# Two transformer blocks: FFN, gated recurrence, cross-attention, rotary attention, pooling

A Trainium2 kernel in Tile, and a series of changes to it. Each change is traced through the code, then its result is given.

Activations are kept as row tiles `Y[t]` and as transposed blocks split into a high and a low part, `Xh` and `Xl`, so that `mm3` builds an accurate product from three matmuls. `Stream` queues weight blocks in the order of use, loads them into three `raw` slots, and `prep_to` splits each half into two pages of the 30-slot `pg` pool; `next` and `take` hand them out in queue order. Matmul results land in eight one-bank PSUM tiles and are evacuated by the scalar and vector engines into pages, temporaries, `Y[t]`, or back into `Xh` and `Xl`. In the second block the generators `u_tiles` and `pools` are advanced step by step before and between attention steps, and `rows_out` projects the attention and pooling outputs into `Y`. Tile derives the waits from the coded order of accesses to each tile.

## The inputs

The reference program's inputs, by name, type and shape:

~~~text
x: float32 [1, 512, 1024]
mem: float32 [1, 256, 1024]
ffn1_w_gate: float32 [1, 1024, 2816]
ffn1_w_up: float32 [1, 1024, 2816]
ffn1_w_down: float32 [1, 2816, 1024]
ln1_g: float32 [1, 1024]
ln1_b: float32 [1, 1024]
w_in: float32 [1, 1024, 3072]
hg_lb_logits: float32 [2, 4, 128]
hg_norm_g: float32 [1, 128]
sg_ln_g: float32 [1, 4, 128]
sg_ln_b: float32 [1, 4, 128]
sg_w_s: float32 [1, 4, 128, 128]
sg_b_s: float32 [1, 4, 128]
w_out: float32 [1, 1024, 1024]
ln2_g: float32 [1, 1024]
ln2_b: float32 [1, 1024]
mem_ln_g: float32 [1, 1024]
mem_ln_b: float32 [1, 1024]
xa_w_q: float32 [1, 1024, 1024]
xa_w_k: float32 [1, 1024, 1024]
xa_w_v: float32 [1, 1024, 1024]
xa_w_o: float32 [1, 1024, 1024]
ln3_g: float32 [1, 1024]
ln3_b: float32 [1, 1024]
ffn2_w_gate: float32 [1, 1024, 2816]
ffn2_w_up: float32 [1, 1024, 2816]
ffn2_w_down: float32 [1, 2816, 1024]
ln4_g: float32 [1, 1024]
ln4_b: float32 [1, 1024]
norm1_g_2: float32 [1, 1024]
w_in_2: float32 [1, 1024, 1280]
q_norm_g_2: float32 [1, 64]
k_norm_g_2: float32 [1, 64]
pool_w_2: float32 [1, 4, 128, 128]
pool_b_2: float32 [1, 4, 128]
pool_scale_2: float32 [1, 512]
w_out_2: float32 [1, 1024, 1024]
norm2_g_2: float32 [1, 1024]
w_gate_2: float32 [1, 1024, 2816]
w_up_2: float32 [1, 1024, 2816]
w_down_2: float32 [1, 2816, 1024]
~~~

## The kernel

This version passes the check below. Parts that the changes do not touch are left out, as marked.

~~~python
from contextlib import ExitStack
import concourse.bass as bass
import concourse.tile as tile
from concourse import mybir
from concourse._compat import with_exitstack
F32 = mybir.dt.float32
F32R = mybir.dt.float32r
U8 = mybir.dt.uint8
AF = mybir.ActivationFunctionType
ALU = mybir.AluOpType
AX = mybir.AxisListType
D = 1024
T = 512
NT = 4
KD = 8
DFF = 2816
NJ = DFF // 128
ALPHA = 2.0 ** 0.25
LN_EPS = 1e-5
RMS_EPS = 1e-6
AHEAD = 3
RAW = 3
LEVELS = (1, 2, 4, 8, 16, 32, 64)
POOL_W = (2, 4, 8, 16)
class Stream:
    def __init__(self, nc, raw_p, pg):
        self.nc, self.raw_p, self.pg = nc, raw_p, pg
        self.blocks = []
        self.left = []
        self.halves = []
        self.raw = {}
        self.loaded = self.done = self.pos = self.live = 0
        self.tiles = {}
    def cols(self, w, c0):
        b = len(self.blocks)
        src = w[:, c0:c0 + 256].rearrange("(k p) c -> p k c", p=128)
        self.blocks.append(([8, 256], [(slice(0, 128), src)]))
        self.left.append(2)
        return [(b, [8, 128], lambda r, i=i: r[:, :, 128 * i:128 * i + 128]) for i in range(2)]
    def rows(self, srcs, nk, ncol):
        b = len(self.blocks)
        self.blocks.append(([nk, ncol], srcs))
        h = 1024 // ncol
        self.left.append(nk // h)
        return [(b, [h, ncol], lambda r, i=i: r[:, h * i:h * i + h, :]) for i in range(nk // h)]
    def rows_of(self, w, r0, nk, c0, ncol):
        src = w[r0:r0 + 128 * nk, c0:c0 + ncol].rearrange("(k p) c -> p k c", p=128)
        return self.rows([(slice(0, 128), src)], nk, ncol)
    def vecs(self, *rows):
        self.blocks.append(([len(rows), D], list(rows)))
        self.left.append(1)
        return len(self.blocks) - 1
    def special(self, load):
        self.blocks.append(([2, D], load))
        self.left.append(1)
        return len(self.blocks) - 1
    def add(self, halves):
        self.halves.extend(halves)
    def load(self, upto=RAW):
        while self.live < upto and self.loaded < len(self.blocks):
            shape, srcs = self.blocks[self.loaded]
            r = self.raw_p.tile([128] + shape, F32, tag="raw", name="raw")
            if callable(srcs):
                srcs(r)
                srcs = []
            for i, src in enumerate(srcs):
                if isinstance(src, tuple):
                    self.nc.sync.dma_start(out=r[src[0]], in_=src[1])
                else:
                    self.nc.sync.dma_start(out=r[:, i, :], in_=src.to_broadcast([128, D]))
            self.raw[self.loaded] = r
            self.loaded += 1
            self.live += 1
    def get(self, b):
        return self.raw[b]
    def free(self, b):
        self.left[b] -= 1
        if self.left[b] == 0:
            self.live -= 1
            del self.raw[b]
            self.load()
    def prep_to(self, i):
        nc = self.nc
        while self.done <= min(i, len(self.halves) - 1):
            b, shape, view = self.halves[self.done]
            r = view(self.raw[b])
            hi = self.pg.tile([128] + shape, F32R, tag="pg", name="whi")
            lo = self.pg.tile([128] + shape, F32R, tag="pg", name="wlo")
# ... lines 89 to 93 left out
    def one(self):
        if self.done - self.pos < 4:
            self.prep_to(self.done)
    def take(self):
        self.prep_to(self.pos)
        self.pos += 1
        return self.tiles.pop(self.pos - 1)
    def next(self):
        self.prep_to(self.pos + AHEAD)
        return self.take()
@with_exitstack
def fused_kernel(ctx, tc, a, out, stop=99):
    nc = tc.nc
    V, A, G, PE = nc.vector, nc.scalar, nc.gpsimd, nc.tensor
    ctx.enter_context(tc.manual_schedule())
    const = ctx.enter_context(tc.tile_pool(name="const", bufs=1))
    raw_p = ctx.enter_context(tc.tile_pool(name="raw", bufs=RAW))
    pg = ctx.enter_context(tc.tile_pool(name="pg", bufs=30))
    tmp = ctx.enter_context(tc.tile_pool(name="tmp", bufs=2))
    sm = ctx.enter_context(tc.tile_pool(name="sm", bufs=9))
    psp = ctx.enter_context(tc.tile_pool(name="psp", bufs=8, space=bass.MemoryType.PSUM))
    def PS():
        return psp.tile([128, 512], F32, tag="ps", name="ps")
    def page(shape, name, dt=F32):
        return pg.tile([128] + list(shape), dt, tag="pg", name=name)
    def small(n, name):
        return sm.tile([128, n], F32, tag="sm" if n < 9 else "smw", name=name)
    def q4(p):
        return p.rearrange("p (a b) -> p a b", a=4)
    def ts(t, n=128):
        return slice(t * n, t * n + n)
    S = Stream(nc, raw_p, pg)
    vec = {}
    def s_ffn(g, u, d, name=None, *vs, early=None, first=False):
        for b in range(NJ // 2):
            if b == 1 and early:
                early()
            hg, hu = S.cols(g, 256 * b), S.cols(u, 256 * b)
            S.add([hg[0], hg[1], hu[0], hu[1]] if first and b == 0 else [hg[0], hu[0], hg[1], hu[1]])
        for n in range(2):
            for j in range(0, NJ, 4):
                S.add(S.rows_of(d, 128 * j, min(4, NJ - j), 512 * n, 512))
                if n == 1 and j == 8 and name:
                    vec[name] = [S.vecs(*v) for v in vs]
    def s_out(part, name=None, *vs):
        for n in range(2):
            for i in range(2):
                S.add(part(n, i))
            if n == 0 and name:
                vec[name] = [S.vecs(*v) for v in vs]
    W1 = {n: a[n][0] for n in a if len(a[n].shape) == 3}
    vr = lambda n: a[n][0:1, :]
    def s_vecs(name, *v):
        vec[name] = [S.vecs(*v)]
    s_ffn(W1["ffn1_w_gate"], W1["ffn1_w_up"], W1["ffn1_w_down"], first=True)
    w_in = W1["w_in"]
    for c in (512, 0, 768, 256):
# ... lines 151 to 161 left out
    for n in range(2):
        for r in (0, 512):
            S.add(S.rows_of(W1["xa_w_v"], r, 4, 512 * n, 512))
    s_out(lambda n, i: S.rows_of(W1["w_out"], (512, 0)[i], 4, 512 * n, 512))
    for c in range(0, D, 256):
        S.add(S.cols(W1["xa_w_q"], c))
        if c == 256:
            s_vecs("ln2", vr("ln2_g"), vr("ln2_b"))
    s_out(lambda n, i: S.rows_of(W1["xa_w_o"], 512 * i, 4, 512 * n, 512))
    s_ffn(W1["ffn2_w_gate"], W1["ffn2_w_up"], W1["ffn2_w_down"], "ln4",
          (vr("ln4_g"), vr("ln4_b")), early=lambda: s_vecs("ln3", vr("ln3_g"), vr("ln3_b")))
    w_in2 = W1["w_in_2"]
    S.add(S.rows_of(w_in2, 0, 8, 512, 256))
    for r in (0, 512):
        S.add(S.rows_of(w_in2, r, 4, 0, 512))
    def load_rot(r):
        for i, n in enumerate(("q_norm_g_2", "k_norm_g_2")):
            nc.sync.dma_start(out=r[:, 0, ts(i, 512)].rearrange("p (t c) -> p t c", t=4),
                              in_=a["c_rope"].rearrange("(t p) s d -> p t (s d)", p=128))
            g = r[:, 1, ts(i)]
            nc.sync.dma_start(out=g[:, 0:64], in_=vr(n).to_broadcast([128, 64]))
            for b in range(4):
                nc.sync.dma_start(out=g[:, 64 + 16 * b:80 + 16 * b],
                                  in_=vr(n)[:, ts(b ^ 1, 16)].to_broadcast([128, 16]))
        nc.sync.dma_start(out=q4(r[:, 1, 256:768]), in_=a["pool_w_2"][0].rearrange("g c d -> c g d"))
        nc.sync.dma_start(out=r[:, 1, 768:832],
                          in_=a["c_edge"].rearrange("(o g) e -> o (g e)", o=1).to_broadcast([128, 64]))
    vec["rot"] = S.special(load_rot)
    for c in (768, 1024):
        S.add(S.cols(w_in2, c))
    w_out2 = W1["w_out_2"]
    def part_out2(n, i):
        c = slice(512 * n, 512 * n + 512)
        if i == 1:
            return S.rows_of(w_out2, 512, 4, 512 * n, 512)
        srcs = [(slice(64 * s, 64 * s + 64),
                 w_out2[256 * s:256 * s + 256, c].rearrange("(i p) c -> p i c", p=64)) for s in range(2)]
        return S.rows(srcs, 4, 512)
    s_out(part_out2)
    s_ffn(W1["w_gate_2"], W1["w_up_2"], W1["w_down_2"])
    ident = const.tile([128, 128], F32, name="ident")
    masks = const.tile([128, 5, 128], U8, name="masks")
    nhalf = const.tile([128, 16], F32, name="nhalf")
    cols_in = const.tile([80, 128], F32, name="cols_in")
    colv = const.tile([128, 80], F32, name="colv")
    lbt = const.tile([128, 2, 4], F32, name="lbt")
    Xh = const.tile([128, KD, T], F32R, name="Xh")
    Xl = const.tile([128, KD, T], F32R, name="Xl")
    Y = [const.tile([128, D], F32, name=f"y{t}") for t in range(NT)]
    nc.sync.dma_start(out=ident, in_=a["c_ident"])
    for t in range(NT):
        nc.sync.dma_start(out=Y[t], in_=a["x"][0, ts(t), :])
        if t == 1:
            S.load(1)
    S.load()
    mf = page([5, 128], "mf")
    nc.sync.dma_start(out=mf, in_=a["c_masks"])
    nc.sync.dma_start(out=cols_in[0:8, :], in_=a["hg_lb_logits"].rearrange("l h d -> (l h) d"))
    nc.sync.dma_start(out=cols_in[8:12, :], in_=a["pool_b_2"][0])
    nc.sync.dma_start(out=cols_in[12:16, :], in_=a["pool_scale_2"].rearrange("o (g c) -> (o g) c", g=4))
    for i, n in enumerate(("norm1_g_2", "norm2_g_2", "ln1_g", "ln1_b", "ln2_g", "ln2_b", "ln3_g", "ln3_b")):
        nc.sync.dma_start(out=cols_in[16 + 8 * i:24 + 8 * i, :], in_=a[n].rearrange("o (k p) -> (o k) p", p=128))
    V.memset(nhalf, -0.5)
    def mm(ps, l, r, start, stop_):
        PE.matmul(ps, lhsT=l, rhs=r, start=start, stop=stop_)
    def mm3(ps, l, r, start, stop_):
        mm(ps, l[0], r[0], start, False)
        mm(ps, l[0], r[1], False, False)
        mm(ps, l[1], r[0], False, stop_)
    def split(hi, lo, src):
        A.activation(out=hi, in_=src, func=AF.Copy)
        V.tensor_tensor(out=lo, in0=src, in1=hi.bitcast(F32), op=ALU.subtract)
    def rsqrt(out_, in_, scale, eps, n):
        V.tensor_scalar(out=out_, in0=in_, scalar1=scale, scalar2=eps, op0=ALU.mult, op1=ALU.add)
        G.tensor_tensor(out=out_, in0=out_, in1=nhalf[:, :n], op=ALU.pow)
    def to_x(src, t):
        for c in range(2):
            p = q4(PS())
            for i in range(4):
                PE.transpose(p[:, i, :], src[c][:, ts(i)], ident)
            split(Xh[:, 4 * c:4 * c + 4, ts(t)], Xl[:, 4 * c:4 * c + 4, ts(t)], p)
    def to_x_affine(src, t, g0, b0=None):
        for c in range(2):
# ... lines 245 to 247 left out
            y = q4(tmp.tile([128, 512], F32, tag="aff", name="aff"))
            for i in range(4):
                g = colv[:, g0 + 4 * c + i:g0 + 4 * c + i + 1]
                if b0 is None:
                    A.activation(out=y[:, i, :], in_=p[:, i, :], func=AF.Copy, scale=g)
                else:
                    A.activation(out=y[:, i, :], in_=p[:, i, :], func=AF.Identity, scale=g,
                                 bias=colv[:, b0 + 4 * c + i:b0 + 4 * c + i + 1])
            hi, lo = Xh[:, 4 * c:4 * c + 4, ts(t)], Xl[:, 4 * c:4 * c + 4, ts(t)]
            V.tensor_copy(out=hi, in_=y)
            V.tensor_tensor(out=lo, in0=y, in1=hi.bitcast(F32), op=ALU.subtract)
    def halves(y):
        return [y[:, ts(i, 512)] for i in range(2)]
    def xk(k):
        return Xh[:, k, :], Xl[:, k, :]
    def sub(p, s):
        return p[0][:, s], p[1][:, s]
    def proj_t(w, ps, s=slice(0, T)):
        for k in range(KD):
            mm3(ps[:, s], (w[0][:, k, :], w[1][:, k, :]), sub(xk(k), s), k == 0, k == KD - 1)
    pend = []
    def start4(first=False):
# ... lines 270 to 289 left out
        for i in range(4):
            proj_t(ws[i], ps[i], slice(256, 512))
            S.one()
            yield ps[i]
    def rows_out(klist, lhs, combine, post, hook=None, lag=1, late=0):
        nh = len(klist) // 2
        for n in range(2):
            ps = [PS() for _ in range(NT)]
            tm = 4 if n else 0
            for i in range(nh - tm):
                if hook:
                    hook(n, i)
                w = S.next()
                for j in range(2):
                    l = lhs(klist[2 * i + j])
                    for t in range(NT):
                        mm3(ps[t], sub(l, ts(t)), (w[0][:, j, :], w[1][:, j, :]),
                            i + j == 0, n == 0 and i == nh - 1 and j == 1)
            if n == 0:
                S.prep_to(S.pos + 1)
                for t in range(NT):
                    combine(t, 0, ps[t])
                continue
            S.prep_to(S.pos + 3)
            ws = [S.take() for _ in range(4)]
            for t in range(NT):
                for i in range(nh - 4, nh):
                    w = ws[i - nh + 4]
                    for j in range(2):
                        mm3(ps[t], sub(lhs(klist[2 * i + j]), ts(t)), (w[0][:, j, :], w[1][:, j, :]),
                            i + j == 0, i == nh - 1 and j == 1)
                    if t == NT - 1 and i < nh - 2:
                        S.one()
                if t == NT - 1 and late:
                    pend.pop(0)()
                    S.prep_to(S.pos + late - 1)
                combine(t, 1, ps[t])
                then = post(t)
                if t >= lag and not (t == NT - 1 and late):
                    pend.pop(0)()
                if then:
                    then()
                if nh == 4:
                    S.one()
            for _ in range(4):
                S.one()
    stat = {}
    def ln_combine(c):
        def f(t, n, ps):
            if n == 0:
                stat[t] = small(12, "st")
            ysl = Y[t][:, ts(n, 512)]
            V.scalar_tensor_tensor(out=ysl, in0=ps, scalar=c, in1=ysl, op0=ALU.mult, op1=ALU.add)
            V.bn_stats(out=stat[t][:, 6 * n:6 * n + 6], in_=ysl)
        return f
    def ln_a(y, st, eps, g):
        mv = small(2, "mv")
        rs = small(1, "rs")
        V.bn_aggr(out=mv, in_=st)
        rsqrt(rs, mv[:, 1:2], 1.0, eps, 1)
        V.scalar_tensor_tensor(out=y, in0=y, scalar=mv[:, 0:1], in1=g, op0=ALU.subtract, op1=ALU.mult)
        return rs
    def ln_b(y, rs, b):
        V.scalar_tensor_tensor(out=y, in0=y, scalar=rs, in1=b, op0=ALU.mult, op1=ALU.add)
    def ln_apply(y, st, eps, g, b):
        ln_b(y, ln_a(y, st, eps, g), b)
    lazy = []
    def ln_post(name, g0):
        def rows(t):
            gb = S.get(vec[name][0])
            V.tensor_tensor(out=Y[t], in0=Y[t], in1=gb[:, 0, :], op=ALU.mult)
            V.tensor_tensor(out=Y[t], in0=Y[t], in1=gb[:, 1, :], op=ALU.add)
            if t == NT - 1:
                S.free(vec[name][0])
        def f(t):
            mv, rs, nb = small(2, "mv"), small(1, "rs"), small(1, "nb")
            V.bn_aggr(out=mv, in_=stat[t])
            rsqrt(rs, mv[:, 1:2], 1.0, LN_EPS / ALPHA ** 2, 1)
            V.scalar_tensor_tensor(out=nb, in0=mv[:, 0:1], scalar=-1.0, in1=rs, op0=ALU.mult, op1=ALU.mult)
            pend.append(lambda: to_x_affine(halves(Y[t]), t, g0, g0 + 8))
            lazy.append(lambda: rows(t))
            return lambda: A.activation(out=Y[t], in_=Y[t], func=AF.Identity, scale=rs, bias=nb)
        return f
    def idle(n=1):
        for _ in range(n):
            if lazy:
                lazy.pop(0)()
    class Rms:
        def __init__(self, t, g0):
            self.t, self.g0 = t, g0
            self.h = [tmp.tile([128, 512], F32, tag=n, name="rmsh") for n in ("sil", "h")]
            self.ss = small(2, "rss")
            for i in range(2):
                A.activation(out=self.h[i], in_=Y[t][:, ts(i, 512)], func=AF.Square, accum_out=self.ss[:, i:i + 1])
        def scale(self):
            ss = self.ss
            V.tensor_tensor(out=ss[:, 0:1], in0=ss[:, 0:1], in1=ss[:, 1:2], op=ALU.add)
            rsqrt(ss[:, 0:1], ss[:, 0:1], 1.0 / D, RMS_EPS, 1)
        def apply(self):
            for i in range(2):
                A.activation(out=self.h[i], in_=Y[self.t][:, ts(i, 512)], func=AF.Copy, scale=self.ss[:, 0:1])
            pend.append(lambda: to_x_affine(self.h, self.t, self.g0))
    def finish():
        while pend:
            pend.pop(0)()
        idle(4)
        for t in range(NT):
            nc.sync.dma_start(out=out[0, ts(t), :], in_=Y[t])
    def ffn(combine, post, lag=1, late=0, first=False):
        hh, hl = {}, {}
        def evac(j, pg_, pu):
            sl = tmp.tile([128, T], F32, tag="sil", name="sil")
            h = tmp.tile([128, T], F32, tag="h", name="h")
# ... lines 403 to 406 left out
            V.tensor_tensor(out=h, in0=sl, in1=pu, op=ALU.mult)
            split(hh[j // 2][:, j % 2, :], hl[j // 2][:, j % 2, :], h)
        ps = list(start4(first))
        if first:
            ps[1], ps[2] = ps[2], ps[1]
# ... lines 412 to 414 left out
        for j in range(2, NJ):
            idle()
            p2 = []
            for _ in range(2):
                w = S.next()
                p = PS()
                proj_t(w, p)
                p2.append(p)
            evac(j, *p2)
        rows_out(list(range(NJ)), lambda k: (hh[k // 2][:, k % 2, :], hl[k // 2][:, k % 2, :]), combine, post,
                 lag=lag, late=late)
    def vectors():
        G.tensor_copy(out=masks, in_=mf)
        p = PS()
        PE.transpose(p[:, 0:80], cols_in, ident[0:80, 0:80])
# ... lines 430 to 438 left out
        V.tensor_scalar(out=lbt[:, 1, :], in0=lbt[:, 0, :], scalar1=-1.0, scalar2=1.0, op0=ALU.mult, op1=ALU.add)
    for t in range(NT):
        if t < 2:
            to_x(halves(Y[t]), t)
        else:
            pend.append(lambda t=t: to_x(halves(Y[t]), t))
    ffn(ln_combine(0.5 / ALPHA), ln_post("ln1", 32), first=True)
    if stop == 1:
        return finish()
# ... lines 448 to 450 left out
    def memory_norm(m):
# ... lines 452 to 459 left out
        return y
    def memory_to_x(m, y):
        for c in range(2):
            p = q4(PS())
            for i in range(4):
                PE.transpose(p[:, i, :], y[:, ts(4 * c + i)], ident)
            split(mh[c][:, :, ts(m)], ml[c][:, :, ts(m)], p)
    hc = [page([2, 512], f"hc{i}") for i in range(2)]
    for dst, src in ((hc[0][:, 0, :], a["sg_ln_g"].rearrange("o g c -> o (g c)")),
                     (hc[0][:, 1, :], a["sg_ln_b"].rearrange("o g c -> o (g c)")),
                     (hc[1][:, 0, :], a["sg_b_s"].rearrange("o g c -> o (g c)"))):
        nc.scalar.dma_start(out=dst, in_=src.to_broadcast([128, 512]))
    nc.scalar.dma_start(out=hc[1][:, 1, 0:128], in_=vr("hg_norm_g").to_broadcast([128, 128]))
    wsn = tmp.tile([128, 512], F32, tag="sil", name="wsn")
    nc.scalar.dma_start(out=q4(wsn), in_=a["sg_w_s"][0].rearrange("g t s -> t g s"))
    lng, lnb, bs = hc[0][:, 0, :], hc[0][:, 1, :], q4(hc[1][:, 0, :])
    hgg = hc[1][:, 1, 0:128]
    G.affine_select(out=q4(wsn), in_=q4(wsn), pattern=[[0, 4], [-1, 128]], compare_op=ALU.is_ge, fill=0.0,
                    base=0, channel_multiplier=1)
    Pp, Up, kp, qp, scT = ([None, None] for _ in range(5))
    ivn, sgn, vn, uT = ([None, None] for _ in range(4))
    v4 = lambda x, n, h: x.rearrange("p a b -> p (a b)").rearrange("p (n s h) -> p n s h", s=2, h=h)
    def gram0(i):
        for s in range(2):
            p = q4(PS())
            for t in range(NT):
                mm(p[:, t, :], kp[i][:, s, ts(t)], qp[i][:, s, ts(t)], True, True)
            V.copy_predicated(out=q4(scT[i][:, s, :]), mask=masks[:, 0:1, :].to_broadcast([128, 4, 128]), data=p)
    def gram(i, l, x):
        h = LEVELS[l]
        m = masks[:, 1 + l // 2, ts(l % 2, 64)].rearrange("p (o n h) -> p o n h", o=1, h=h)
        p = PS()
        for s in range(2):
            for t in range(NT):
                right = x[:, s, ts(t)].rearrange("p (n s h) -> p n s h", s=2, h=h)[:, :, 1, :]
                mm(p[:, ts(4 * s + t, 64)], x[:, s, ts(t)], right, True, True)
        for s in range(2):
            o = scT[i][:, s, :].rearrange("p (t n s h) -> p t n s h", t=4, s=2, h=h)[:, :, :, 1, :]
            V.copy_predicated(out=o, mask=m.to_broadcast([128, 4, 64 // h, h]),
                              data=p[:, ts(s, 256)].rearrange("p (t n h) -> p t n h", t=4, h=h))
    def level(i, l):
        h = LEVELS[l]
        n = 512 // h
        qk = page([2, T], "qk")
        qv, kv, pv, uv, xv = (v4(x, n, h) for x in (qp[i], kp[i], Pp[i], Up[i], qk))
        end = lambda s: pv[:, :, s, h - 1:h].to_broadcast([128, n, h])
        V.tensor_tensor(out=xv[:, :, 1, :], in0=qv[:, :, 1, :], in1=pv[:, :, 1, :], op=ALU.mult)
        if h == 1:
            V.tensor_copy(out=xv[:, :, 0, :], in_=kv[:, :, 0, :])
            V.tensor_copy(out=uv[:, :, 0, :], in_=pv[:, :, 1, :])
        else:
            V.tensor_tensor(out=xv[:, :, 0, :], in0=kv[:, :, 0, :], in1=uv[:, :, 0, :], op=ALU.mult)
            V.tensor_tensor(out=uv[:, :, 0, :], in0=uv[:, :, 0, :], in1=end(1), op=ALU.mult)
        V.tensor_tensor(out=pv[:, :, 1, :], in0=pv[:, :, 1, :], in1=end(0), op=ALU.mult)
        return qk
    pe_end = const.tile([128, 4, NT], F32, name="pe_end")
    def hg_jobs(i):
        qk = {}
        def first():
            gram0(i)
            qk[0] = level(i, 0)
        def mid(l):
            def f():
                x = qk.pop(l - 1)
                gram(i, l - 1, x)
                qk[l] = level(i, l)
            return f
        def last():
            x = qk.pop(6)
            gram(i, 6, x)
            V.tensor_copy(out=pe_end[:, 2 * i:2 * i + 2, :],
                          in_=Pp[i].rearrange("p a (t s) -> p a t s", s=128)[:, :, :, 127])
            V.tensor_tensor(out=kp[i], in0=kp[i], in1=Up[i], op=ALU.mult)
            V.tensor_tensor(out=qp[i], in0=qp[i], in1=Pp[i], op=ALU.mult)
        return [first] + [mid(l) for l in range(1, 7)] + [last]
    def fz_evac(h, ps):
        i, s = divmod(h, 2)
        if s == 0:
            Pp[i], kp[i] = page([2, T], "hp"), page([2, T], "hk")
            Up[i], scT[i] = page([2, T], "hu"), page([2, T], "hsc")
            G.memset(Up[i], 1.0)
            G.memset(scT[i], 0.0)
        f, k = Pp[i][:, s, :], kp[i][:, s, :]
        A.activation(out=f, in_=ps, func=AF.Sigmoid)
        A.activation(out=k, in_=ps, func=AF.Sigmoid, scale=-1.0)
        V.tensor_scalar(out=f, in0=f, scalar1=lbt[:, 1, h:h + 1], scalar2=lbt[:, 0, h:h + 1],
                        op0=ALU.mult, op1=ALU.add)
        V.tensor_scalar(out=k, in0=k, scalar1=lbt[:, 1, h:h + 1], scalar2=None, op0=ALU.mult)
    def q_evac(h, ps):
        if h % 2 == 0:
            qp[h // 2] = page([2, T], "hq")
        A.activation(out=qp[h // 2][:, h % 2, :], in_=ps, func=AF.Copy)
    jobs = []
    def job():
        idle()
        if jobs:
            jobs.pop(0)()
    def col_tile():
        w = S.next()
        p = PS()
        proj_t(w, p)
        return p
    def row_tiles():
        ps = [PS() for _ in range(NT)]
        for i in range(4):
            w = S.next()
            for j in range(2):
                for t in range(NT):
                    mm3(ps[t], sub(xk(2 * i + j), ts(t)), (w[0][:, j, :], w[1][:, j, :]),
                        i + j == 0, i == 3 and j == 1)
            if i < 3:
                job()
        return ps
    for n, p in enumerate(start4()):
        (fz_evac if n < 2 else q_evac)(n % 2, p)
    mem_n = [memory_norm(m) for m in range(2)]
    jobs += hg_jobs(0)
    for n in range(2):
        fz_evac(2 + n, col_tile())
        job()
    for n in range(2):
        q_evac(2 + n, col_tile())
        job()
        memory_to_x(n, mem_n[n])
    jobs += hg_jobs(1)
    for t, p in enumerate(row_tiles()):
        if t % 2 == 0:
            ivn[t // 2] = page([2, 512], "iv")
        A.activation(out=ivn[t // 2][:, t % 2, :], in_=p, func=AF.Copy)
    job()
    for t, p in enumerate(row_tiles()):
        if t % 2 == 0:
            sgn[t // 2] = page([2, 512], "sgn")
        A.activation(out=sgn[t // 2][:, t % 2, :], in_=p, func=AF.Silu)
    job()
    for x in sgn:
        xx = x.rearrange("p a (h c) -> p (a h) c", c=128)
        V.tensor_tensor(out=xx, in0=xx, in1=hgg.unsqueeze(1).to_broadcast([128, 8, 128]), op=ALU.mult)
    for t, p in enumerate(row_tiles()):
        if t % 2 == 0:
# ... lines 600 to 607 left out
    def state(t):
        p = q4(PS())
        for h in range(4):
            PE.transpose(p[:, h, :], kp[h // 2][:, h % 2, ts(t)], ident)
        kun[t] = q4(kup[t // 2][:, t % 2, :])
        A.activation(out=kun[t], in_=p, func=AF.Copy)
    def delta(t):
        p = q4(PS())
        for h in range(4):
            mm(p[:, h, :], kun[t][:, h, :], ivn[t // 2][:, t % 2, ts(h)], True, True)
        ss_[t] = q4(stp[t // 2][:, t % 2, :])
        if t == 0:
# ... lines 620 to 624 left out
    def hg_out(t):
        p = q4(PS())
        for h in range(4):
            mm(p[:, h, :], scT[h // 2][:, h % 2, ts(t)], ivn[t // 2][:, t % 2, ts(h)], True, t == 0)
            if t:
                mm(p[:, h, :], qp[h // 2][:, h % 2, ts(t)], ss_[t - 1][:, h, :], False, True)
        o = tmp.tile([128, 512], F32, tag="h", name="hgo")
        s4 = small(4, "hss")
# ... lines 633 to 639 left out
    def hg_to_x(t, o):
        p = q4(PS())
        for h in range(4):
            PE.transpose(p[:, h, :], o[:, ts(h)], ident)
        split(Xh[:, 0:4, ts(t)], Xl[:, 0:4, ts(t)], p)
    def v_norm(t):
        v = vn[t // 2][:, t % 2, :]
# ... lines 647 to 659 left out
    wT = tmp.tile([128, 512], F32, tag="sil", name="wT")
    def w_to_cols():
        p = q4(PS())
        for g in range(4):
            PE.transpose(p[:, g, :], q4(wsn)[:, g, :], ident)
        A.activation(out=q4(wT), in_=p, func=AF.Copy)
    def u_evac(g, p):
        if g % 2 == 0:
            uT[g // 2] = page([2, T], "uT")
        A.activation(out=uT[g // 2][:, g % 2, :], in_=p, func=AF.Gelu_apprx_tanh)
    def gate(g):
        p = q4(PS())
        for n in range(NT):
            mm(p[:, n, :], vn[n // 2][:, n % 2, ts(g)], q4(wT)[:, g, :], True, True)
        o = tmp.tile([128, 512], F32, tag="h", name="sgo")
        V.tensor_tensor(out=q4(o), in0=p, in1=bs[:, g:g + 1, :].to_broadcast([128, 4, 128]), op=ALU.add)
        V.tensor_tensor(out=o, in0=o, in1=uT[g // 2][:, g % 2, :], op=ALU.mult)
        split(Xh[:, 4 + g, :], Xl[:, 4 + g, :], o)
# ... lines 678 to 729 left out
    def xq_evac(h, p2):
        qh[h], ql[h] = page([2, T], "xqh", F32R), page([2, T], "xql", F32R)
        for i in range(2):
            split(qh[h][:, i, :], ql[h][:, i, :], p2[i])
# ... lines 734 to 754 left out
    def xprob(h):
        pTh[h], pTl[h] = page([2, T], "xth", F32R), page([2, T], "xtl", F32R)
        for m in range(2):
            p = q4(PS())
            for t in range(NT):
                PE.transpose(p[:, t, :], pr[h][:, t, ts(m)], ident)
            split(q4(pTh[h][:, m, :]), q4(pTl[h][:, m, :]), p)
    def xpv(h):
        oh[h], ol[h] = page([2, T], "xoh", F32R), page([2, T], "xol", F32R)
        for i in range(2):
            p = PS()
            c = slice(256 * h + 128 * i, 256 * h + 128 * i + 128)
            for m in range(2):
                mm3(p, (Vh[m][:, c], Vl[m][:, c]), (pTh[h][:, m, :], pTl[h][:, m, :]), m == 0, m == 1)
            split(oh[h][:, i, :], ol[h][:, i, :], p)
# ... lines 770 to 787 left out
    def xhook(n, i):
        if n == 0 and i == 2:
            xprob(3)
        if n == 0 and i == 3:
            xpv(3)
# ... lines 793 to 805 left out
        def then():
            rms[t] = Rms(t, 16)
            if t == NT - 1:
                rms[t].scale()
                rms[t].apply()
                S.free(vec["ln4"][0])
# ... lines 812 to 828 left out
    def rope_a(t):
        x = qkv[t]
        r = page([640], "rr")
        s10 = small(10, "s10")
        A.activation(out=r, in_=x[:, 0:640], func=AF.Square)
        V.tensor_reduce(out=s10, in_=r.rearrange("p (h d) -> p h d", d=64), axis=AX.X, op=ALU.add)
        rsqrt(s10, s10, 1.0 / 64, RMS_EPS, 10)
        rtmp[t] = (r, s10)
    def rope_b(t):
# ... lines 838 to 840 left out
        x10 = x[:, 0:640].rearrange("p (h d) -> p h d", d=64)
        V.tensor_tensor(out=x10, in0=x10, in1=s10.unsqueeze(2).to_broadcast([128, 10, 64]), op=ALU.mult)
        for i, (lo, nh) in enumerate(((0, 8), (512, 2))):
            sl = slice(lo, lo + 64 * nh)
            tb = tab[i][:, t, :]
            h64 = lambda z: z[:, sl].rearrange("p (h d) -> p h d", d=64)
            h16 = lambda z, s: z[:, sl].rearrange("p (h a s d) -> p h a s d", h=nh, a=2, s=2)[:, :, :, s, :]
            V.tensor_tensor(out=h64(r), in0=h64(x), in1=tb[:, 0:64].unsqueeze(1).to_broadcast([128, nh, 64]),
                            op=ALU.mult)
            for s in range(2):
                sn = tb[:, 64:128].rearrange("p (a s d) -> p a s d", a=2, s=2)[:, :, s, :]
                V.tensor_tensor(out=h16(m, s), in0=h16(x, 1 - s),
                                in1=sn.unsqueeze(1).to_broadcast([128, nh, 2, 16]), op=ALU.mult)
        V.tensor_tensor(out=r, in0=r, in1=m, op=ALU.add)
        qs[t] = page([8, 2, 64], "qs", F32R)
        ks[t] = page([2, 4, 64], "ks", F32R)
        r8 = r[:, 0:512].rearrange("p (h d) -> p h d", d=64)
        split(qs[t][:, :, 0, :], qs[t][:, :, 1, :], r8)
        k2 = r[:, 512:640].rearrange("p (h d) -> p h d", d=64)
        split(ks[t][:, :, 0, :], ks[t][:, :, 2, :], k2)
        V.tensor_copy(out=ks[t][:, :, 1, :], in_=ks[t][:, :, 0, :].bitcast(F32))
        V.tensor_copy(out=ks[t][:, :, 3, :], in_=ks[t][:, :, 2, :].bitcast(F32))
        for v in range(2):
            d = slice(64 * v, 64 * v + 64)
            split(Vph[:, v, t, d], Vpl[:, v, t, d], x[:, 640 + 64 * v:704 + 64 * v])
    qw = []
    kw = []
    def kv_rows(t):
        p = PS()
        for i in range(2):
            if t == 0:
                kw.append(S.take())
            for j in range(4):
                k = 4 * i + j
                mm3(p[:, 0:256], sub(xk(k), ts(t)), (kw[i][0][:, j, :], kw[i][1][:, j, :]), k == 0, k == 7)
        qkv[t] = page([768], "qkv")
        A.activation(out=qkv[t][:, 512:768], in_=p[:, 0:256], func=AF.Copy)
    def q_rows(t):
        p = PS()
        for i in range(4):
            if t == 0:
                qw.append(S.take())
            for j in range(2):
                k = 2 * i + j
                mm3(p, sub(xk(k), ts(t)), (qw[i][0][:, j, :], qw[i][1][:, j, :]), k == 0, k == 7)
        A.activation(out=qkv[t][:, 0:512], in_=p, func=AF.Copy)
    for t in range(NT):
        if t == 0:
            kv_rows(0)
# ... lines 890 to 903 left out
    rope_b(3)
    up = {}
    def u_tiles():
        for g in range(4):
            w = S.next()
            p = PS()
            for k in range(KD):
                mm3(p, (w[0][:, k, :], w[1][:, k, :]), xk(k), k == 0, k == KD - 1)
                if k < KD - 1:
                    yield
            u = up[g] = page([528], "pu")
            G.memset(u[:, 0:8], 0.0)
            G.memset(u[:, 520:528], 0.0)
            A.activation(out=u[:, 8:520], in_=p, func=AF.Copy)
            yield
    poh, pol = [], []
    def pools():
        for g, w in enumerate(POOL_W):
            src = up[g]
            lo, hi, h = 0, 528, 1
            while h < w:
                dst = page([528], "pscr")
                b, f = (1, 0) if h == 1 else (h // 2, h // 2)
                lo, hi = lo + b, hi - f
                V.tensor_tensor(out=dst[:, lo:hi], in0=src[:, lo - b:hi - b], in1=src[:, lo + f:hi + f], op=ALU.add)
                src = dst
                h *= 2
                yield
            V.tensor_tensor(out=src[:, 8:16], in0=src[:, 8:16], in1=edge[:, g, 0:8], op=ALU.mult)
            V.tensor_tensor(out=src[:, 512:520], in0=src[:, 512:520], in1=edge[:, g, 8:16], op=ALU.mult)
            o = tmp.tile([128, T], F32, tag="h", name="pld")
            V.scalar_tensor_tensor(out=o, in0=src[:, 8:520], scalar=1.0 / w, in1=up[g][:, 8:520],
                                   op0=ALU.mult, op1=ALU.subtract)
            for _ in range(3):
                yield
            p = PS()
            mm(p, q4(pw)[:, g, :], o, True, True)
            yield
            o2 = tmp.tile([128, T], F32, tag="sil", name="plo")
            V.tensor_scalar(out=o2, in0=p, scalar1=colv[:, 8 + g:9 + g], scalar2=colv[:, 12 + g:13 + g],
                            op0=ALU.add, op1=ALU.mult)
            if g % 2 == 0:
                poh.append(page([2, T], "poh", F32R))
                pol.append(page([2, T], "pol", F32R))
            split(poh[-1][:, g % 2, :], pol[-1][:, g % 2, :], o2)
            yield
    ug, pgen = u_tiles(), pools()
    for _ in range(32):
        next(ug)
    kT = [page([2, T], "kT", F32R) for _ in range(2)]
    for v in range(2):
        for i in range(2):
            p = q4(PS())
            for t in range(NT):
                PE.transpose(p[:, t, :], ks[t][:, v, 2 * i:2 * i + 2, :].rearrange("p a d -> p (a d)").bitcast(F32),
                             ident)
            A.activation(out=q4(kT[i][:, v, :]), in_=p, func=AF.Copy)
    order = [0, 4, 1, 5, 2, 6, 3, 7]
    qT = [page([2, T], "qT", F32R) for _ in range(4)]
    for n, e in enumerate(order):
        p = q4(PS())
        for t in range(NT):
            PE.transpose(p[:, t, :], qs[t][:, e, :, :].rearrange("p a d -> p (a d)").bitcast(F32), ident)
        A.activation(out=q4(qT[n // 2][:, n % 2, :]), in_=p, func=AF.Copy)
    aprob, aTh, aTl, asum, apv = {}, {}, {}, {}, {}
    def ascore(n, t):
# ... lines 970 to 976 left out
        l = qT[n // 2][:, n % 2, ts(t)]
        mm(p, l, kT[0][:, e // 4, :], True, False)
        mm(p, l, kT[1][:, e // 4, :], False, True)
        yield
        V.tensor_reduce(out=nm, in_=p, axis=AX.X, op=ALU.max, negate=True)
        yield
        A.activation(out=aprob[n, t // 2][:, t % 2, :], in_=p, func=AF.Exp, bias=nm, accum_out=sme)
        yield
    def anorm(n, t):
# ... lines 986 to 988 left out
        if t % 2:
            A.activation(out=z, in_=z, func=AF.Copy, scale=sme)
        else:
            V.tensor_scalar(out=z, in0=z, scalar1=sme, scalar2=None, op0=ALU.mult)
    def atrans(n, s):
# ... lines 994 to 996 left out
        p = q4(PS())
        for t in range(NT):
            PE.transpose(p[:, t, :], aprob[n, t // 2][:, t % 2, ts(s)], ident)
        hi, lo = q4(aTh[n, s // 2][:, s % 2, :]), q4(aTl[n, s // 2][:, s % 2, :])
        A.activation(out=hi, in_=p, func=AF.Copy)
        return lambda: V.tensor_tensor(out=lo, in0=p, in1=hi.bitcast(F32), op=ALU.subtract)
    def apvs(n, s):
        i, v = n // 2, n % 2
# ... lines 1005 to 1008 left out
        if v + s == 4:
            split(Xh[:, i, :], Xl[:, i, :], apv[i])
    sc = {}
    def score(i):
        if i < 32:
            sc[i] = ascore(i // 4, i % 4)
            next(sc[i])
    none = lambda: None
    score(0)
    for i in range(32 + 8):
        lo = atrans((i - 6) // 4, (i - 6) % 4) if 0 <= i - 6 < 32 else none
        score(i + 1)
        if i < 32:
# ... lines 1022 to 1028 left out
        if next(ug, 0) == 0 or i % 2:
            next(pgen, 0)
    def add_combine(t, n, ps):
        ysl = Y[t][:, ts(n, 512)]
        V.tensor_tensor(out=ysl, in0=ysl, in1=ps, op=ALU.add)
    def n2_post(t):
        r = Rms(t, 24)
        r.scale()
        return r.apply
    def rest(n, i):
        if n == 0 and i < 2:
            for _ in range(40):
                next(pgen, 0)
                if i == 0 and _ == 12:
                    break
        if n == 0 and i == 2:
            S.free(vec["rot"])
    def mixed(k):
        return xk(k) if k < 4 else (poh[k // 2 - 2][:, k % 2, :], pol[k // 2 - 2][:, k % 2, :])
    rows_out(list(range(8)), mixed, add_combine, n2_post, rest)
    if stop == 5:
        return finish()
    def out_combine(t, n, ps):
        add_combine(t, n, ps)
        nc.sync.dma_start(out=out[0, ts(t), ts(n, 512)], in_=Y[t][:, ts(n, 512)])
    ffn(out_combine, lambda t: None, lag=9)
_INS = ['x', 'mem', 'ffn1_w_gate', 'ffn1_w_up', 'ffn1_w_down', 'ln1_g', 'ln1_b', 'w_in', 'hg_lb_logits',
        'hg_norm_g', 'sg_ln_g', 'sg_ln_b', 'sg_w_s', 'sg_b_s', 'w_out', 'ln2_g', 'ln2_b', 'mem_ln_g',
        'mem_ln_b', 'xa_w_q', 'xa_w_k', 'xa_w_v', 'xa_w_o', 'ln3_g', 'ln3_b', 'ffn2_w_gate', 'ffn2_w_up',
        'ffn2_w_down', 'ln4_g', 'ln4_b', 'norm1_g_2', 'w_in_2', 'q_norm_g_2', 'k_norm_g_2', 'pool_w_2',
        'pool_b_2', 'pool_scale_2', 'w_out_2', 'norm2_g_2', 'w_gate_2', 'w_up_2', 'w_down_2']
def _constants():
    import numpy as np
    i = np.arange(128)
    s, t = i[:, None], i[None, :]
    masks = [s == t]
    for h in LEVELS:
        right = t[:, t[0] % (2 * h) >= h]
        masks.append((s // (2 * h) == right // (2 * h)) & (s % (2 * h) < h))
    masks = np.concatenate(masks + [np.zeros((128, 64), bool)], 1).astype(np.float32).reshape(128, 5, 128)
    pos = np.arange(T)
    freq = 10000.0 ** (-np.arange(16) / 16.0)
    rows = (pos // 64)[:, None] * freq
    cols = (pos % 64)[:, None] * freq
    cos = np.concatenate([np.cos(rows), np.cos(rows), np.cos(cols), np.cos(cols)], 1)
    sin = np.concatenate([-np.sin(rows), np.sin(rows), -np.sin(cols), np.sin(cols)], 1)
    rope = np.stack([cos, sin], 1).astype(np.float32)
    edge = np.ones((4, 16), np.float32)
    for g, w in enumerate(POOL_W):
        cnt = np.minimum(pos - w // 2 + w, T) - np.maximum(pos - w // 2, 0)
        edge[g, :8] = w / cnt[:8]
        edge[g, 8:] = w / cnt[-8:]
    return {"c_ident": np.eye(128, dtype=np.float32), "c_masks": masks, "c_rope": rope, "c_edge": edge}
def kernel(**inputs):
    import numpy as _np
    import concourse.bacc as _bacc
    import concourse.tile as _tile
    from concourse import mybir as _mybir
    from concourse.bass_utils import run_bass_kernel_spmd as _run
    nc = _bacc.Bacc("TRN2", target_bir_lowering=False, num_devices=1)
    arrays, aps = {}, {}
    data = {n: _np.ascontiguousarray(inputs[n]) for n in _INS}
    data.update(_constants())
    for name, v in data.items():
        arrays[f"in_{name}_dram"] = v
        aps[name] = nc.dram_tensor(f"in_{name}_dram", v.shape, _mybir.dt.from_np(v.dtype), kind="ExternalInput").ap()
    out = nc.dram_tensor("out_0_dram", (1, T, D), _mybir.dt.float32, kind="ExternalOutput").ap()
# ... lines 1096 to 1100 left out
~~~

## The check

Each version is built for the chip and then run in the instruction-level simulator with its race detector on. The run must end, and the outputs must be finite and agree with the reference within bounds. A version can fail by a data race (a PSUM bank conflict among them), a semaphore race, a deadlock, NaN or inf, wrong values, a read of memory that it has not written, or a refusal by the build. The simulator fills memory that was never written with NaN and refuses most reads of bytes that still belong to an earlier tile. Tile gives a tile its slot at its first write; tiles of one tag take their slots in the order in which the code first writes them, while other ready work may be reordered; a deadlock over slots is found when the kernel is built.

## Change 1, to the kernel above

This one passes the check and is taken as given; a later change starts from it.

~~~diff
--- before.py
+++ after.py
@@ -200,7 +200,7 @@
     s_out(part_out2)
     s_ffn(W1["w_gate_2"], W1["w_up_2"], W1["w_down_2"])
     ident = const.tile([128, 128], F32, name="ident")
-    masks = const.tile([128, 5, 128], U8, name="masks")
+    masks = const.tile([128, 8, 128], U8, name="masks")
     nhalf = const.tile([128, 16], F32, name="nhalf")
     cols_in = const.tile([80, 128], F32, name="cols_in")
     colv = const.tile([128, 80], F32, name="colv")
@@ -214,7 +214,7 @@
         if t == 1:
             S.load(1)
     S.load()
-    mf = page([5, 128], "mf")
+    mf = page([8, 128], "mf")
     nc.sync.dma_start(out=mf, in_=a["c_masks"])
     nc.sync.dma_start(out=cols_in[0:8, :], in_=a["hg_lb_logits"].rearrange("l h d -> (l h) d"))
     nc.sync.dma_start(out=cols_in[8:12, :], in_=a["pool_b_2"][0])
@@ -478,25 +478,14 @@
                     base=0, channel_multiplier=1)
     Pp, Up, kp, qp, scT = ([None, None] for _ in range(5))
     ivn, sgn, vn, uT = ([None, None] for _ in range(4))
+    mask = lambda l: masks[:, l:l + 1, :].to_broadcast([128, 4, 128])
     v4 = lambda x, n, h: x.rearrange("p a b -> p (a b)").rearrange("p (n s h) -> p n s h", s=2, h=h)
-    def gram0(i):
-        for s in range(2):
+    def gram(i, l, lk, rk):
+        for hh_ in range(2):
             p = q4(PS())
             for t in range(NT):
-                mm(p[:, t, :], kp[i][:, s, ts(t)], qp[i][:, s, ts(t)], True, True)
-            V.copy_predicated(out=q4(scT[i][:, s, :]), mask=masks[:, 0:1, :].to_broadcast([128, 4, 128]), data=p)
-    def gram(i, l, x):
-        h = LEVELS[l]
-        m = masks[:, 1 + l // 2, ts(l % 2, 64)].rearrange("p (o n h) -> p o n h", o=1, h=h)
-        p = PS()
-        for s in range(2):
-            for t in range(NT):
-                right = x[:, s, ts(t)].rearrange("p (n s h) -> p n s h", s=2, h=h)[:, :, 1, :]
-                mm(p[:, ts(4 * s + t, 64)], x[:, s, ts(t)], right, True, True)
-        for s in range(2):
-            o = scT[i][:, s, :].rearrange("p (t n s h) -> p t n s h", t=4, s=2, h=h)[:, :, :, 1, :]
-            V.copy_predicated(out=o, mask=m.to_broadcast([128, 4, 64 // h, h]),
-                              data=p[:, ts(s, 256)].rearrange("p (t n h) -> p t n h", t=4, h=h))
+                mm(p[:, t, :], lk[:, hh_, ts(t)], rk[:, hh_, ts(t)], True, True)
+            V.copy_predicated(out=q4(scT[i][:, hh_, :]), mask=mask(l), data=p)
     def level(i, l):
         h = LEVELS[l]
         n = 512 // h
@@ -516,17 +505,17 @@
     def hg_jobs(i):
         qk = {}
         def first():
-            gram0(i)
+            gram(i, 0, kp[i], qp[i])
             qk[0] = level(i, 0)
         def mid(l):
             def f():
                 x = qk.pop(l - 1)
-                gram(i, l - 1, x)
+                gram(i, l, x, x)
                 qk[l] = level(i, l)
             return f
         def last():
             x = qk.pop(6)
-            gram(i, 6, x)
+            gram(i, 7, x, x)
             V.tensor_copy(out=pe_end[:, 2 * i:2 * i + 2, :],
                           in_=Pp[i].rearrange("p a (t s) -> p a t s", s=128)[:, :, :, 127])
             V.tensor_tensor(out=kp[i], in0=kp[i], in1=Up[i], op=ALU.mult)
@@ -577,10 +566,10 @@
     for n in range(2):
         fz_evac(2 + n, col_tile())
         job()
+        memory_to_x(n, mem_n[n])
     for n in range(2):
         q_evac(2 + n, col_tile())
         job()
-        memory_to_x(n, mem_n[n])
     jobs += hg_jobs(1)
     for t, p in enumerate(row_tiles()):
         if t % 2 == 0:
@@ -1061,11 +1050,8 @@
     import numpy as np
     i = np.arange(128)
     s, t = i[:, None], i[None, :]
-    masks = [s == t]
-    for h in LEVELS:
-        right = t[:, t[0] % (2 * h) >= h]
-        masks.append((s // (2 * h) == right // (2 * h)) & (s % (2 * h) < h))
-    masks = np.concatenate(masks + [np.zeros((128, 64), bool)], 1).astype(np.float32).reshape(128, 5, 128)
+    masks = [s == t] + [(s // (2 * h) == t // (2 * h)) & (s % (2 * h) < h) & (t % (2 * h) >= h) for h in LEVELS]
+    masks = np.ascontiguousarray(np.stack(masks, 1).astype(np.float32))
     pos = np.arange(T)
     freq = 10000.0 ** (-np.arange(16) / 16.0)
     rows = (pos // 64)[:, None] * freq
~~~

## Change 2, on top of change 1

This one passes the check and is taken as given; later changes start from it.

~~~diff
--- before.py
+++ after.py
@@ -937,7 +937,7 @@
             split(poh[-1][:, g % 2, :], pol[-1][:, g % 2, :], o2)
             yield
     ug, pgen = u_tiles(), pools()
-    for _ in range(32):
+    for _ in range(16):
         next(ug)
     kT = [page([2, T], "kT", F32R) for _ in range(2)]
     for v in range(2):
~~~

## Change 3, on top of change 2

~~~diff
--- before.py
+++ after.py
@@ -905,7 +905,6 @@
             G.memset(u[:, 520:528], 0.0)
             A.activation(out=u[:, 8:520], in_=p, func=AF.Copy)
             yield
-    poh, pol = [], []
     def pools():
         for g, w in enumerate(POOL_W):
             src = up[g]
@@ -931,10 +930,7 @@
             o2 = tmp.tile([128, T], F32, tag="sil", name="plo")
             V.tensor_scalar(out=o2, in0=p, scalar1=colv[:, 8 + g:9 + g], scalar2=colv[:, 12 + g:13 + g],
                             op0=ALU.add, op1=ALU.mult)
-            if g % 2 == 0:
-                poh.append(page([2, T], "poh", F32R))
-                pol.append(page([2, T], "pol", F32R))
-            split(poh[-1][:, g % 2, :], pol[-1][:, g % 2, :], o2)
+            split(Xh[:, 4 + g, :], Xl[:, 4 + g, :], o2)
             yield
     ug, pgen = u_tiles(), pools()
     for _ in range(16):
@@ -1032,9 +1028,7 @@
                     break
         if n == 0 and i == 2:
             S.free(vec["rot"])
-    def mixed(k):
-        return xk(k) if k < 4 else (poh[k // 2 - 2][:, k % 2, :], pol[k // 2 - 2][:, k % 2, :])
-    rows_out(list(range(8)), mixed, add_combine, n2_post, rest)
+    rows_out(list(range(8)), xk, add_combine, n2_post, rest)
     if stop == 5:
         return finish()
     def out_combine(t, n, ps):
~~~

The pooling outputs are split directly into blocks 4 to 7 of `Xh` and `Xl`, the pages `poh` and `pol` go away, and `rows_out` reads all eight blocks through `xk`. Two things are to be checked: whether `u_tiles` has issued its last read of `Xh[:, 4 + g, :]` and `Xl[:, 4 + g, :]` before `pools` writes them, and whether `xk(k)` pairs each pooling group with its rows of `w_out_2`.

`u_tiles` reads all eight blocks for each group, one `k` a step. Sixteen steps before the loop finish groups 0 and 1, so group 2 runs at i = 0 to 7 and group 3 at i = 8 to 15, reading block 4 at i = 12. While `ug` runs, `next(ug, 0)` returns None and `pools` moves only at odd i. Its group 0 has w = 2: one addition step, three steps of the waiting loop, the matmul step, and the step with `split(Xh[:, 4 + g, :], Xl[:, 4 + g, :], o2)`. That sixth step falls at i = 11.

Block 4 is therefore replaced one pass before group 3 multiplies it. Tile keeps the coded order, so nothing races; `up[3]` sums pooled values in place of channels 512 to 639 of the normalized input. Groups 1 to 3 split at i = 20, 28 and 37, after the last read.

`rows_of(w_out2, 512, 4, 512 * n, 512)` puts rows 512 + 128g in plane g, and `xk(4 + g)` is group g, so the pairing is right. Block 7 still carries the corrupted `up[3]` into every output column.

Verdict: it gives wrong values.

Result: the version gave wrong values.

~~~text
output 0 (1, 512, 1024): relative error 4.346e-01 (under 2e-2 is asked for); farthest at (0, 500, 115): -2.1051902770996094 for 8.573902130126953
~~~

## Change 4, on top of change 2

~~~diff
--- before.py
+++ after.py
@@ -192,7 +192,7 @@
     w_out2 = W1["w_out_2"]
     def part_out2(n, i):
         c = slice(512 * n, 512 * n + 512)
-        if i == 1:
+        if i == 0:
             return S.rows_of(w_out2, 512, 4, 512 * n, 512)
         srcs = [(slice(64 * s, 64 * s + 64),
                  w_out2[256 * s:256 * s + 256, c].rearrange("(i p) c -> p i c", p=64)) for s in range(2)]
~~~

The condition in `part_out2` becomes `i == 0`, so the block from row 512 of `w_out2` is queued first in each column half and the two-source block second. Two things are to be checked: whether the weight rows that `S.next` and `S.take` return match the operand `mixed(k)` at each step of `rows_out`, and whether both sources of the two-source block fill its `raw` tile before `prep_to` reads it.

`s_out` calls `part(n, 0)` and then `part(n, 1)`, and `S.add` appends their halves in that order. With `ncol` = 512 each half holds two row planes, so a block gives two halves. `rows_out` uses half i with `klist[2 * i + j]`, in the `S.next` loop for n = 0 and through `ws` for n = 1. Halves 0 and 1 thus meet k = 0 to 3, and halves 2 and 3 meet k = 4 to 7.

`mixed(k)` is `xk(k)`, the attention output, for k < 4, and `poh`, `pol` for the rest. Now halves 0 and 1 carry rows 512 to 1023 of `w_out2`, which belong to the pooling groups, and halves 2 and 3 carry rows 0 to 511, arranged for the attention heads. Both operands are contracted with the other's weights in both column halves, so all of `Y` receives wrong sums.

The two sources of the other block go to partitions 0 to 63 and 64 to 127 of one `raw` tile. `load` issues both DMAs ahead of the read in `prep_to`, and Tile makes that read wait for both writes. That tile is complete; only its place in the queue is wrong.

Verdict: it gives wrong values.

Result: the version gave wrong values.

~~~text
output 0 (1, 512, 1024): relative error 1.269e+00 (under 2e-2 is asked for); farthest at (0, 116, 815): -17.407787322998047 for 14.355245590209961
~~~

## Change 5, on top of change 2

~~~diff
--- before.py
+++ after.py
@@ -1032,9 +1032,7 @@
                     break
         if n == 0 and i == 2:
             S.free(vec["rot"])
-    def mixed(k):
-        return xk(k) if k < 4 else (poh[k // 2 - 2][:, k % 2, :], pol[k // 2 - 2][:, k % 2, :])
-    rows_out(list(range(8)), mixed, add_combine, n2_post, rest)
+    rows_out(list(range(8)), xk, add_combine, n2_post, rest)
     if stop == 5:
         return finish()
     def out_combine(t, n, ps):
~~~

The helper `mixed` is removed, and the output projection reads all eight of its left operands through `xk`, while `pools` still writes `poh` and `pol`. Two things are to be checked: whether blocks 4 to 7 of `Xh` and `Xl` hold the pooling outputs when `rows_out` reads them, and whether the `poh` and `pol` pages release their `pg` slots in time for later pages.

`pools` ends each group with `split(poh[-1][:, g % 2, :], pol[-1][:, g % 2, :], o2)`, which writes pages and leaves `Xh` and `Xl` alone. `apvs` writes `Xh[:, i, :]` with i = n // 2 for n = 0 to 7, so it reaches blocks 0 to 3 only. Blocks 4 to 7 were filled by `to_x_affine` from `Rms(t, 16)`, whose c = 1 pass writes `Xh[:, 4 * c:4 * c + 4, ts(t)]`. They are the normalized input that `u_tiles` reads as `xk(k)`.

When `rows_out` asks for k = 4 to 7, `xk` therefore returns channels 512 to 1023 of that normalized input. The weights beside it are rows 512 to 1023 of `w_out2`, meant for the four pooling groups. Half of the contraction uses the wrong operand, for every row and both column halves, and `add_combine` adds the result to `Y`.

The four `poh` and `pol` pages have no reader after `split`, which reads the high part back to form the low one. Each pair's last access is the split of group 1 or group 3, ahead of `rows_out`, so their slots return earlier than in the version it starts from. Slots are safe; the pooling result is lost.

Verdict: it gives wrong values.

Result: the version gave wrong values.

~~~text
output 0 (1, 512, 1024): relative error 1.065e+00 (under 2e-2 is asked for); farthest at (0, 269, 304): -8.129663467407227 for 17.004074096679688
~~~
